# A change to a kernel

A Trainium2 kernel in raw Bass. Each change is traced through the code before it is run; then its result is given, and at the end why.

## The inputs

From the reference program:

~~~python
D_MODEL = 1024
BATCH = 1
SEQ = 512
DEPTH = 2
GRID_W = 64
CTX_LEN = 256
EPS = 1e-6
F_GROUPS = 4
F_GROUP_DIM = D_MODEL // 16
F_WIDTH = F_GROUPS * F_GROUP_DIM
M_HEADS = 4
M_HEAD_DIM = 3 * D_MODEL // 32
M_WIDTH = M_HEADS * M_HEAD_DIM
M_CHUNK = 64
K_CONV = 5
A_HEADS = 4
A_NOPE = 64
A_ROPE = 32
A_V = 3 * D_MODEL // 32
A_WIDTH = A_HEADS * A_V
Q_LORA = D_MODEL // 4
KV_LORA = D_MODEL // 8
Q_BLOCK = 128
ROPE_THETA = 10000.0
MLP_HIDDEN = 4 * D_MODEL
IN_WIDTHS = (F_WIDTH, M_WIDTH, M_WIDTH, M_WIDTH, M_WIDTH, 4 * M_HEADS, Q_LORA, KV_LORA, A_ROPE)
IN_WIDTH = F_WIDTH + 4 * M_WIDTH + 4 * M_HEADS + Q_LORA + KV_LORA + A_ROPE
MIX_WIDTH = F_WIDTH + M_WIDTH + A_WIDTH
HEAD_DIM = 64
A_Q_HEADS = 8
A_KV_HEADS = 2
B_GROUPS = ((128, 1), (512, 4), (2048, 16))
B_HEADS = 4
N_B = len(B_GROUPS)
D_FF = 4 * D_MODEL
A_Q_W = A_Q_HEADS * HEAD_DIM
A_KV_W = A_KV_HEADS * HEAD_DIM
B_W = B_HEADS * HEAD_DIM
IN_W = sum(IN_SIZES)
_drawn_inputs = setup_inputs
def setup_inputs(seed=0):
    out = dict(first_inputs(seed))
    for name, value in second_inputs(seed + 1).items():
        if name != "x":
            out[name + "_2"] = value
    return out
def setup_inputs(seed=0):
    import zlib
    import numpy as np
    out = dict(_drawn_inputs(seed))
    spreads = {}
    factors = {'g_norm1': 8.0,
     'g_norm2': 4.667,
     'g_mlstm': 8.0,
     'g_q_norm': 8.0,
     'g_kv_norm': 8.0,
     'g_final': 3.007,
     'g_mix_2': 4.308,
     'q_norm_a_2': 8.0,
     'k_norm_a_2': 8.0,
     'q_norm_b_2': 8.0,
     'k_norm_b_2': 8.0}
    for name, (base, spread) in spreads.items():
        noise = np.random.default_rng([zlib.crc32(name.encode()), seed]).standard_normal(out[name].shape)
        drawn = base * np.exp(spread * noise) if base else spread * noise
        out[name] = __import__('jax').numpy.asarray(drawn.astype(out[name].dtype))
    for name, factor in factors.items():
        out[name] = (out[name] * factor).astype(out[name].dtype)
    return out
~~~

## The kernel

This version passes the check below. Parts that the changes do not touch are left out, as marked.

~~~python
from contextlib import ExitStack, contextmanager
import concourse.bass as bass
from concourse import mybir
P = 128
D = 1024
KC = D // P
S = 512
C = 256
T_ALL = S + C
NT = S // P
NTC = T_ALL // P
EPS = 1e-6
MH, MD = 4, 96
NOPE, ROPE, AV = 64, 32, 96
FG = 64
HID = 4096
GRP = 512
# ... lines 18 to 20 left out
HEADW = 2 * QS * 2 + KS + VS
PCOLS = 128
# ... lines 23 to 31 stand in the diff
ACT = mybir.ActivationFunctionType
AX = mybir.AxisListType
class Tally:
    def __init__(self, engine, name, per_pass):
        self.e, self.name, self.per_pass = engine, name, per_pass
        self.count, self.frames, self.tile, self.path = {}, [], 0, ()
    def _value(self, key):
        value = self.count.get(key, 0)
        for i, per in self.frames:
# ... lines 41 to 43 left out
    def next(self, key, k=1):
        self.count[key] = self.count.get(key, 0) + k
        return self._value(key)
# ... lines 47 to 49 left out
    def loop(self, n, name):
        where = (self.name, *self.path, name)
        per = self.per_pass.get(where, {})
        start = dict(self.count)
        tile = self.tile
        with self.e.Fori(0, n) as i:
            self.frames.append((i, per))
            self.path = (*self.path, name)
            yield i
            self.path = self.path[:-1]
# ... lines 60 to 65 stand in the diff
def segments(n):
    return [(0, S)] if n == S else [(0, S), (S, n)]
def program(nc, io, per_pass):
    with ExitStack() as ctx:
        def sb(name, shape, dt=F32):
            return ctx.enter_context(nc.sbuf_tensor(name, shape, dt))
        def sem(name):
            return ctx.enter_context(nc.semaphore(name))
        x = sb("x", [P, KC, T_ALL])
        h_hi = sb("h_hi", [P, KC, T_ALL], F32R)
        h_lo = sb("h_lo", [P, KC, T_ALL], F32R)
# ... lines 77 to 79 left out
        w_lo = [sb(f"w_lo{i}", [P, TILE], F32R) for i in range(2)]
        raw = [sb(f"raw{i}", [P, TILE]) for i in range(2)]
        arena = sb("arena", [P, ARENA])
# ... lines 83 to 91 stand in the diff
        eps = sb("eps", [P, 1])
        small = sb("small", [P, 80])
        pp = [ctx.enter_context(nc.psum_tensor(f"pair{i}", [P, PAIR_COLS], F32)) for i in range(4)]
        H32, U32 = h_hi[:].bitcast(F32), u_hi[:].bitcast(F32)
# ... lines 96 to 98 left out
        def area(off, *shape, parts=P):
            n = 1
            for s in shape:
                n *= s
            assert off + n <= ARENA, (off, shape)
            v = arena[0:parts, off:off + n]
            if len(shape) == 2:
                v = v.rearrange("p (a b) -> p a b", b=shape[1])
            if len(shape) == 3:
                v = v.rearrange("p (a b c) -> p a b c", b=shape[1], c=shape[2])
            return v
# ... lines 110 to 112 left out
        tile_used = sem("tile_used")
        job_act = sem("job_for_act")
        job_dve = sem("job_for_dve")
        pair_free = [sem(f"pair_free{i}") for i in range(4)]
        phase = sem("phase_done")
        phase_seen = sem("phase_seen")
        own_act = sem("own_act")
# ... lines 120 to 126 stand in the diff
        act_pe = sem("act_pe")
        dve_act = sem("dve_act")
        dve_pe = sem("dve_pe")
# ... lines 130 to 137 left out
        sq_free = sem("square_free")
# ... lines 139 to 145 left out
        y_done = sem("y_scaled")
        yt_free = sem("y_transposed_free")
# ... lines 148 to 154 stand in the diff
        n_t = [area((4 + i) * T_ALL, T_ALL) for i in range(2)]
        n_f = [area((6 + i) * T_ALL, T_ALL) for i in range(2)]
        m_r = [area((8 + i) * T_ALL, T_ALL) for i in range(2)]
# ... lines 158 to 166 stand in the diff
        emc = area(984, NTC, 36)
        va = area(1200, NTC, MH, MD + 1)
# ... lines 169 to 299 left out
        S_PAIR = (1, 0, 1, 0, 1, 0)
        @block.sync
# ... lines 302 to 307 stand in the diff
                    sp.wait_ge(w_lo_done, t.next(w_lo_done))
                    sp.dma_start(raw[slot][:], io["wt"][i * 2 + slot]).then_inc(raw_in[slot], 16)
            for slot in range(2):
                sp.wait_ge(raw_in[slot], 16 * (n_tiles // 2))
            sp.wait_ge(phase, N_PHASES * 4)
            sp.dma_start(io["out"], x[:, :, 0:S]).then_inc(out_done, 16)
            sp.wait_ge(out_done, 16)
        @block.tensor
# ... lines 316 to 322 stand in the diff
                pe.wait_ge(phase, t.next(phase, 4))
                pe.sem_inc(phase_seen, 1)
            def take_pair(p):
                pe.wait_ge(pair_free[p], t.next(pair_free[p]))
            def pair_read(p):
                pe.wait_ge(pair_free[p], t.now(pair_free[p], 1))
# ... lines 329 to 335 left out
            def feature_job(w, kc, rows, c0, m, width, rhs, n, p, signal, k_wait=None):
                take_pair(p)
                for k in range(kc):
                    if k_wait:
                        k_wait(k)
                    for i, (a, b) in enumerate(passes(w, rhs)):
                        for lo, hi in segments(n):
                            mm = pe.matmul(pp[p][0:m, lo:hi], a[0:rows, k * width + c0:k * width + c0 + m],
                                           b[0:rows, k, lo:hi], start=(k == 0 and i == 0),
                                           stop=(k == kc - 1 and i == 2))
                mm.then_inc(signal, 1)
            def plain_job(p, parts, signal):
                take_pair(p)
                for out, a, b, first, last in parts:
                    mm = pe.matmul(out, a, b, start=first, stop=last)
                mm.then_inc(signal, 1)
            U, H = (u_hi, u_lo), (h_hi, h_lo)
            def token_job(w, c0, m, width, toks, p, signal):
                take_pair(p)
                for at, tok in toks:
                    for k in range(KC):
                        for i, (a, b) in enumerate(passes(H, w)):
# ... lines 358 to 380 stand in the diff
                    w = tile()
                    if j == 0:
                        pair_read(0)
                        pair_read(1)
                    for c in range(per_tile):
# ... lines 386 to 410 stand in the diff
                nt = n // P
# ... lines 412 to 521 left out
            def mla(n):
# ... lines 523 to 537 left out
                for h in range(MH):
# ... lines 539 to 546 left out
                    for i in range(NTC):
                        at = i * AV if i < 3 else S + (i - 3) * AV
                        mm = pe.matmul(pp[1][:, at:at + AV], a_ckv[:, i * P:(i + 1) * P],
                                       a_hw[:, 4 * QS + KS:HEADW], start=True, stop=True)
                    mm.then_inc(job_act, 1)
                    pair_read(0)
                    pair_read(1)
                    pe.wait_ge(dve_pe, t.next(dve_pe))
# ... lines 555 to 579 stand in the diff
                for j in range(4):
                    rope_chunks(1, 1, P, True)
# ... lines 582 to 600 left out
            def gates():
# ... lines 602 to 607 left out
                for _ in range(4):
                    w = tile()
                    for c in range(2):
                        take_pair(c)
                        for out, ks in ((0, range(4)), (S, range(4, 6))):
                            for k in ks:
                                for i, (a, b) in enumerate(passes(w, (u6_hi, u6_lo))):
                                    mm = pe.matmul(pp[c][:, out:out + S], a[:, k * 256 + c * P:k * 256 + (c + 1) * P],
                                                   b[:, k, :], start=(k == ks[0] and i == 0),
                                                   stop=(k == ks[-1] and i == 2))
                        mm.then_inc(tile_used if c else job_dve, 1)
                barrier()
                for _ in range(4):
                    w = tile()
# ... lines 622 to 645 stand in the diff
            t = Tally(act, "act", per_pass)
            for p in range(4):
                act.sem_inc(pair_free[p], 1)
            def barrier():
                act.drain().then_inc(phase, 1)
                act.wait_ge(phase, t.next(phase, 4))
                act.sem_inc(phase_seen, 1)
            def finish(ins, *signals):
                ins.then_inc(own_act, 1)
                act.wait_ge(own_act, t.next(own_act))
                for s in signals:
                    act.sem_inc(s, 1)
            def split():
                slot = t.tile % 2
                t.tile += 1
                act.wait_ge(raw_in[slot], t.next(raw_in[slot], 16))
                act.wait_ge(tile_used, t.next("split"))
                act.activation(w_hi[slot][:], raw[slot][:], ACT.Copy).then_inc(w_hi_done, 1)
            def job(last=False):
                if last:
                    act.wait_ge(tile_used, t.now("split", 1))
                else:
                    act.wait_ge(job_act, t.next(job_act))
            def rsqrt_mean(out, psum, width, p, to=act_dve):
# ... lines 670 to 704 stand in the diff
                            job(last=c == 1)
# ... lines 706 to 716 stand in the diff
                    act.activation(f_pf[:, c, 0:n], pp[c][:, 0:n], ACT.Copy).then_inc(pair_free[c], 1)
                for c in range(2):
                    job()
                    act.activation(u_hi[:, c, 0:n], pp[c][:, 0:n], ACT.Copy).then_inc(act_dve, 1)
# ... lines 721 to 797 left out
            def mla(n, layer):
# ... lines 799 to 815 left out
                for h in range(MH):
                    job()
                    act.activation(a_kt[0:64, :], pp[0][0:64, 0:T_ALL], ACT.Copy).then_inc(pair_free[0], 1)
                    job()
                    act.activation(a_vh[:, 0:3, :].rearrange("p a b -> p (a b)"), pp[1][:, 0:288], ACT.Copy)
                    act.activation(a_vh[:, 3:6, :].rearrange("p a b -> p (a b)"), pp[1][:, S:S + 288], ACT.Copy)\
                       .then_inc(pair_free[1], 1)
# ... lines 823 to 830 stand in the diff
                        split()
                    job(last=closes and i % per_tile == per_tile - 1)
                    act.wait_ge(rope_done, t.next(rope_done) + (1 if count == 1 else 0))
                    act.activation(r_qg[i % 2], pp[i % 2][:, 0:S], ACT.Copy,
                                   scale=prm[:, col + i:col + i + 1]).then_inc(act_pool, 1)
                    act.activation(r_sq[i % 2], pp[i % 2][:, 0:S], ACT.Square).then_inc(pair_free[i % 2], 1)
                product(0)
                for i in range(count):
                    if i + 1 < count:
                        product(i + 1)
# ... lines 841 to 847 stand in the diff
                    job(last=i == 1)
                    act.activation(g_va[:, 2 * i:2 * i + 2, :].rearrange("p a b -> p (a b)"), pp[i][:, 0:256], ACT.Copy)\
                       .then_inc(pair_free[i], 1)
# ... lines 851 to 866 left out
            def gates():
# ... lines 868 to 875 left out
                for i in range(4):
                    split()
                    for c in range(2):
# ... lines 879 to 910 stand in the diff
            t = Tally(dve, "dve", per_pass)
            dve.sem_inc(w_lo_done, 2)
            dve.sem_inc(sq_free, 2)
            dve.sem_inc(decay_free, 2)
            dve.sem_inc(num_free, 1)
            dve.sem_inc(yt_free, 1)
            dve.sem_inc(rope_done, 2)
            def barrier():
                dve.drain().then_inc(phase, 1)
                dve.wait_ge(phase, t.next(phase, 4))
                dve.sem_inc(phase_seen, 1)
            def finish(ins, *signals):
                ins.then_inc(own_dve, 1)
                dve.wait_ge(own_dve, t.next(own_dve))
                for s in signals:
                    dve.sem_inc(s, 1)
            def split():
                slot = t.tile % 2
                t.tile += 1
                t.next("split")
                dve.wait_ge(w_hi_done, t.next(w_hi_done))
                dve.tensor_tensor(w_lo[slot][:], raw[slot][:], w_hi[slot][:].bitcast(F32), ALU.subtract)\
                   .then_inc(w_lo_done, 1)
            def job(last=False):
                if last:
                    dve.wait_ge(tile_used, t.now("split", 1))
                else:
# ... lines 938 to 998 stand in the diff
                            dve.wait_ge(hid_hi, t.next(hid_hi))
                            dve.wait_ge(hid_full, t.next(hid_full) + 2)
                            dve.tensor_tensor(u_lo[:, 2 * half + c, 0:n], m_f[c][:, 0:n], U32[:, 2 * half + c, 0:n],
                                              ALU.subtract).then_inc(hid_lo, 1)
                    for half in range(2):
# ... lines 1004 to 1012 stand in the diff
                    dve.tensor_copy(f_v[:, i, :], pp[i % 2][:, 0:512]).then_inc(pair_free[i % 2], 1)
                for c in range(2):
                    heard()
                    dve.tensor_tensor(u_lo[:, c, 0:n], pp[c][:, 0:n], U32[:, c, 0:n], ALU.subtract)\
                       .then_inc(pair_free[c], 1)
                out_proj(n, 1, 8)
            def mlstm(n):
# ... lines 1020 to 1026 left out
                F, B_ = slice(0, 32), slice(32, 36)
# ... lines 1028 to 1138 left out
                        dve.tensor_scalar(nbc[:, c:c + 1], mxc[:, c:c + 1], -u["scale"], None, ALU.mult)\
# ... lines 1140 to 1151 left out
            def mla(n):
# ... lines 1153 to 1172 left out
                for h in range(MH):
# ... lines 1174 to 1176 left out
                    dve.tensor_tensor(a_t1, pp[0][0:96, 0:S], a_cos, ALU.mult).then_inc(pair_free[0], 1)
                    job()
# ... lines 1179 to 1185 stand in the diff
                    if (i + 1) % per_tile == 0 and i + 1 < count:
                        split()
                    job()
                    finish(dve.tensor_tensor(r_tm[i % 2], pp[3][:, 0:S], b_sin, ALU.mult), pair_free[3])
                    dve.wait_ge(pool_dve, t.next(pool_dve))
                    finish(dve.tensor_tensor(r_tm[i % 2], r_tm[i % 2], r_qc, ALU.add))
# ... lines 1192 to 1198 stand in the diff
                    attend(pair_units("gqa"), gqa_dest(j))
# ... lines 1200 to 1207 left out
            def gates():
# ... lines 1209 to 1217 left out
                for i in range(4):
                    split()
                    for c in range(2):
# ... lines 1221 to 1227 left out
                        dve.tensor_tensor(h_lo[:, j, 0:S], a, H32[:, j, 0:S], ALU.subtract)
                barrier()
                for i in range(4):
# ... lines 1231 to 1259 stand in the diff
            t = Tally(pool, "pool", per_pass)
            pool.sem_inc(hid_full, 2)
            pool.sem_inc(hid_lo, 2)
            def barrier():
# ... lines 1264 to 1277 stand in the diff
            def mlstm(n):
# ... lines 1279 to 1282 left out
                for a in range(2):
                    pool.memset(pad[a][:, 0:2], 0.0)
                    pool.memset(pad[a][:, 258:260], 0.0)
                    ins = pool.memset(pad[a][:, 772:774], 0.0)
                ins.then_inc(pool_dve, 1)
                for h in range(MH):
# ... lines 1289 to 1293 left out
                    for j in range(NTC):
# ... lines 1295 to 1297 left out
                        for d in range(2):
                            diag = spans(j, d, ctx_q)[1]
                            sign = 1 if d == 0 else -1
                            ins = pool.affine_select(out=dec[d][j % 2][:, diag:diag + P], in_=negm_b[d][:, diag:diag + P],
# ... lines 1302 to 1304 left out
            def rope_chunks(count, slots):
                for i in range(count):
                    pool.wait_ge(act_pool, t.next(act_pool))
                    pool.wait_ge(rope_done, t.next(rope_done) + 1)
                    pool.tensor_tensor(r_qc, r_qg[i % slots], b_cos, ALU.mult).then_inc(pool_dve, 1)
            pool.memset(ones[:], 1.0)
            pool.memset(eps[:], EPS)
# ... lines 1312 to 1329 stand in the diff
                pool.wait_ge(const_in["dilated"], t.next("dilated", 32))
                rope_chunks(12, 2)
# ... lines 1332 to 1339 stand in the diff
    k = w.shape[0] // rows
    t = np.zeros((P, TILE), w.dtype)
    t[:rows, :k * w.shape[1]] = w.reshape(k, rows, -1).transpose(1, 0, 2).reshape(rows, -1)
# ... lines 1343 to 1353 left out
    tiles = []
# ... lines 1355 to 1418 left out
    f4 = np.float32
# ... lines 1420 to 1435 left out
    fconst = np.concatenate(parts + [fb], 1).astype(f4)
# ... lines 1437 to 1448 left out
        (np.concatenate([np.cos(v) for v in (a16[0], a16[0], a16[1], a16[1])]),
         np.concatenate([-np.sin(a16[0]), np.sin(a16[0]), -np.sin(a16[1]), np.sin(a16[1])]),
         np.arange(64).reshape(2, 2, 16)[:, ::-1].reshape(-1)),
# ... lines 1452 to 1456 left out
        for half in range(2):
# ... lines 1458 to 1466 left out
    return dict(fconst=fconst, mrope=mrope, brope=brope, mask=mask.reshape(P, -1), ident=np.eye(P, dtype=f4))
B_COLS = 2 * P + 2 * S
def _pack(a):
    import numpy as np
    f4 = np.float32
    out = _constants()
    out["wt"] = _weights(a)
    def cols(v):
        return v.reshape(-1, P).T
    x = np.concatenate([a["x"][0], a["ctx"][0]], 0)
    out["xt"] = np.ascontiguousarray(x.T.reshape(KC, P, T_ALL).transpose(1, 0, 2).reshape(P, -1))
# ... lines 1478 to 1484 stand in the diff
        i = l % 2
        b, w = (a["b_mod"], a["w_mod"]) if first else (a["b_ada_2"], a["w_ada_2"])
        g1, g2 = (a["g_norm1"], a["g_norm2"]) if first else (a["g_mix_2"], a["g_mlp_2"])
        c0, c1 = (a["c"][0], a["c_ctx"]) if first else (a["c_2"][0], a["c_2"][0])
        prm[l, :, PB:PB + 48] = cols(b[i])
# ... lines 1490 to 1496 stand in the diff
            bg = a["b_gates"][i].reshape(2, 2, MH)
            for d in range(2):
                prm[l, 32 * d:32 * d + MH, PBI] = bg[d, 0]
# ... lines 1500 to 1508 left out
        else:
            prm[l, :, PQA] = np.tile(a["q_norm_a_2"][i], 2)
            prm[l, :, PKA] = np.tile(a["k_norm_a_2"][i], 2)
# ... lines 1512 to 1518 stand in the diff
    io = {k: nc.dram_tensor(f"in_{k}_dram", v.shape, F32, kind="ExternalInput").ap() for k, v in arrays.items()}
    io["out"] = nc.dram_tensor("out_dram", _OUT, F32, kind="ExternalOutput").ap()
# ... lines 1521 to 1533 left out
~~~

## The check

Each version is built for the chip and then run in the instruction-level simulator with its race detector on. The run must end, and the outputs must be finite and agree with the reference within bounds. A version can fail by a data race, a semaphore race, a deadlock, NaN or inf, wrong values, a read of memory that it has not written, or a refusal by the build. The simulator fills memory that was never written with NaN and refuses most reads of bytes that still belong to an earlier tile. The race detector takes semaphore waits and drains, with what follows from them, as order. Queue order serves between TensorE's matmuls and transposes, except in the row-tile case below; on another engine it does not order a compute instruction's write after an earlier compute instruction's read, whatever the distance. It also counts as data races, when nothing orders them, two engines on one PSUM bank and 32-partition quadrant, reads included; two matmuls from different row tiles of one tiling mode into one bank and quadrant; and two Pool instructions in which different Q7 cores both read or both write the same 16 partitions, the cores being counted from each operand's start partition. A wait on an engine's compute instruction covers its earlier compute instructions. Most reads of SBUF or PSUM bytes last written under another tensor's name are refused, padding included.

## Change 1, to the kernel above

~~~diff
--- before.py
+++ after.py
@@ -23,9 +23,10 @@
 NEG = -1e30
 PB, PG1, PG2, PGQ, PGKV, PBI, PBF, PCONV, PGM = 0, 48, 56, 64, 66, 67, 68, 69, 109
 PQA, PKA, PQB = 64, 65, 66
-MODT = 12
+MODT = 24
+MOD_FIRST, MOD_RING = 6, 3
 ARENA = 15360
-N_PHASES = 1 + 2 * 8 + 1 + 2 * 9 + 1
+N_PHASES = 1 + 2 * 5 + 1 + 2 * 6 + 1
 F32 = mybir.dt.float32
 F32R = mybir.dt.float32r
 ALU = mybir.AluOpType
@@ -60,6 +61,7 @@
             self.frames.pop()
         assert (self.tile - tile) % 2 == 0, where
         step = {k: v - start.get(k, 0) for k, v in self.count.items() if v != start.get(k, 0)}
+        assert per in ({}, step), where
         self.per_pass[where] = step
         for k, v in step.items():
             self.count[k] += (n - 1) * v
@@ -83,9 +85,7 @@
         ident = sb("ident", [P, P])
         ones = sb("ones", [P, P])
         prm = sb("prm", [P, PCOLS])
-        cvec = sb("cvec", [P, KC, 2])
-        cexp = sb("cexp", [P, KC, 2])
-        cact = sb("cact", [P, KC, 2])
+        cact = sb("cact", [P, 4, KC, 2])
         mod = sb("mod", [P, 48, 2])
         gain = sb("gain", [P, 2, KC, 2])
         gfin = sb("gfin", [P, KC])
@@ -120,7 +120,7 @@
         own_dve = sem("own_dve")
         own_pool = sem("own_pool")
         const_in = {n: sem(f"const_in_{n}") for n in ("start", "fourier", "mla", "gqa", "dilated", "prm")}
-        mod_in = [sem(f"mod_in{i}") for i in range(3)]
+        mod_in = [sem(f"mod_in{i}") for i in range(MOD_FIRST)]
         mod_used = sem("mod_used")
         act_dve = sem("act_dve")
         act_pool = sem("act_pool")
@@ -148,7 +148,13 @@
         head_w = sem("head_weights_in")
         out_done = sem("out_done")
         x_in = sem("x_in")
-        mod_tile = [area(i * KC * 512, KC, 512) for i in range(3)]
+        x_done = sem("x_chunk_final")
+        h_ready = sem("h_chunk_ready")
+        t_even = sem("x_scaled_even")
+        mod_first = [area(i * KC * 256, KC, 256) for i in range(MOD_FIRST)]
+        mod_ring = [area(12 * T_ALL + i * KC * 256, KC, 256) for i in range(MOD_RING)]
+        cvec = area(MOD_FIRST * KC * 256, 4, KC, 2)
+        cexp = area(MOD_FIRST * KC * 256 + 4 * KC * 2, 4, KC, 2)
         n_sq = [area(i * T_ALL, T_ALL) for i in range(2)]
         n_acc = area(2 * T_ALL, T_ALL)
         n_r = area(3 * T_ALL, T_ALL)
@@ -158,9 +164,9 @@
         m_f = [area((10 + i) * T_ALL, T_ALL) for i in range(2)]
         f_pf = area(0, 2, T_ALL)
         f_v = area(1536, NTC, 512)
-        f_c = area(4608, 2, NT, S)
-        f_cc = area(8704, 2, 2, C)
-        f_b = area(9728, 256)
+        f_c = area(8 * T_ALL, 2, NT, S)
+        f_cc = area(8 * T_ALL + 2 * NT * S, 2, 2, C)
+        f_b = area(8 * T_ALL + 2 * NT * S + 4 * C, 256)
         F_CONST = 2 * NT * S + 2 * 2 * C + 256
         g_negm = area(0, T_ALL, parts=36)
         ac = area(768, NTC, 36)
@@ -302,6 +308,13 @@
         def _(sp):
             t = Tally(sp, "sp", per_pass)
             sp.dma_start(x[:].rearrange("p a b -> p (a b)"), io["xt"]).then_inc(x_in, 16)
+            with t.loop(MODT // MOD_FIRST, "mod") as i:
+                for s in range(MOD_FIRST):
+                    used = t.next(mod_used)
+                    if s % 2 == 0:
+                        sp.wait_ge(mod_used, used)
+                        sp.dma_start(mod_first[s].rearrange("p a b -> p (a b)"), io["modw"][i * MOD_FIRST + s])\
+                          .then_inc(mod_in[s], 16)
             n_tiles = io["wt"].shape[0]
             with t.loop(n_tiles // 2, "tiles") as i:
                 for slot in range(2):
@@ -316,7 +329,7 @@
         def _(pe):
             t = Tally(pe, "pe", per_pass)
             pe.sem_inc(tile_used, 2)
-            pe.sem_inc(mod_used, 3)
+            pe.sem_inc(mod_used, MOD_FIRST)
             pe.sem_inc(pv_done, 2)
             def barrier():
                 pe.drain().then_inc(phase, 1)
@@ -358,23 +371,26 @@
                             mm = pe.matmul(pp[p][:, at:at + m], a[:, k, tok], b[:, k * width + c0:k * width + c0 + m],
                                            start=(k == 0 and i == 0), stop=(k == KC - 1 and i == 2))
                 mm.then_inc(signal, 1)
-            def mod_phase():
-                barrier()
+            def mod_products(layer, slots, i):
+                for s, w in enumerate(slots):
+                    pe.wait_ge(mod_in[s], t.next(mod_in[s], 16))
+                    for c in range(2):
+                        for k in range(KC):
+                            mm = pe.matmul(pp[3][:, bass.ds(i * (4 * len(slots)) + (S + s * 4 + c * 2), 2)],
+                                           w[:, k, c * P:(c + 1) * P], cact[:, layer, k, :],
+                                           start=(k == 0), stop=(k == KC - 1))
+                    mm.then_inc(mod_used, 1)
+            def first_mod():
                 pe.wait_ge(dve_pe, t.next(dve_pe))
                 pe.sem_inc(phase_seen, 1)
-                with t.loop(MODT // 3, "mod") as i:
-                    for s in range(3):
-                        pe.wait_ge(mod_in[s], t.next(mod_in[s], 16))
-                        for c in range(4):
-                            for k in range(KC):
-                                mm = pe.matmul(pp[3][:, bass.ds(i * 24 + (S + s * 8 + c * 2), 2)],
-                                               mod_tile[s][:, k, c * P:(c + 1) * P], cact[:, k, :],
-                                               start=(k == 0), stop=(k == KC - 1))
-                        mm.then_inc(mod_used, 1)
+                with t.loop(MODT // MOD_FIRST, "mod") as i:
+                    mod_products(0, mod_first, i)
             def norm(n):
                 barrier()
                 pe.wait_ge(dve_pe, t.next(dve_pe))
                 plain_job(0, [(pp[0][:, a:b], ones[:], n_acc[:, a:b], True, True) for a, b in segments(n)], job_act)
+            def h_wait(k):
+                pe.wait_ge(h_ready, t.next(h_ready))
             def out_proj(kc, rows, n, tiles, per_tile, c_wide):
                 j = 0
                 for _ in range(tiles):
@@ -386,25 +402,29 @@
                         feature_job(w, kc, rows, c * P, P, c_wide, U, n, j % 2,
                                     tile_used if c == per_tile - 1 else job_dve)
                         j += 1
-            def mlp_group(n):
-                for _ in range(2):
+            def mlp_group(n, layer, i, first_group):
+                for half in range(2):
                     w = tile()
                     for c in range(2):
-                        feature_job(w, KC, P, c * P, P, 256, H, n, c, tile_used if c else job_act)
+                        feature_job(w, KC, P, c * P, P, 256, H, n, c, tile_used if c else job_act,
+                                    h_wait if first_group and half == c == 0 else None)
                 for half in range(2):
                     w = tile()
                     for c in range(4):
                         first = (lambda k: pe.wait_ge(hid_lo, t.next(hid_lo) + 2)) if half == 0 and c == 0 else None
                         feature_job(w, 4, P, c * P, P, 512, U, n, c % 2, tile_used if c == 3 else job_dve, first)
-            def mlp(n):
-                barrier()
-                with t.loop(HID // GRP, "mlp"):
-                    mlp_group(n)
+                if layer < 3:
+                    mod_products(layer + 1, mod_ring, i)
+            def mlp(n, layer):
+                mlp_group(n, layer, 0, True)
+                with t.loop(HID // GRP - 2, f"mlp{layer}") as i:
+                    mlp_group(n, layer, i + 1, False)
+                mlp_group(n, layer, HID // GRP - 1, False)
             def fourier(n):
-                barrier()
                 w = tile()
                 for c in range(2):
-                    feature_job(w, KC, P, c * P, P, 256, H, n, c, tile_used if c else job_act)
+                    feature_job(w, KC, P, c * P, P, 256, H, n, c, tile_used if c else job_act,
+                                None if c else h_wait)
                 pair_read(0)
                 pair_read(1)
                 pe.wait_ge(const_in["fourier"], t.next("fourier", 16))
@@ -555,25 +575,26 @@
                     attend(head_units(n // P, a_qt, a_kt, a_vh, 96 ** -0.5, AV, True, a_p, a_pt, a_y))
                 pe.wait_ge(yt_free, t.now(yt_free, 1))
                 out_proj(MH, 96, n, 2, 4, 512)
-            def rope_chunks(count, per_tile, width, closes):
+            def rope_chunks(count, per_tile, width, closes, k_wait=None):
                 w = [None]
                 def product(i):
                     if i % per_tile == 0:
                         w[0] = tile()
                     last = closes and i % per_tile == per_tile - 1
-                    feature_job(w[0], KC, P, (i % per_tile) * P, P, width, H, S, i % 2, tile_used if last else job_act)
+                    feature_job(w[0], KC, P, (i % per_tile) * P, P, width, H, S, i % 2, tile_used if last else job_act,
+                                k_wait if i == 0 else None)
                 product(0)
                 for i in range(count):
                     if i + 1 < count:
                         product(i + 1)
                     pair_read(i % 2)
+                    if k_wait:
+                        pe.wait_ge(const_in["gqa"], t.next("gqa", 16))
                     plain_job(2, [(pp[2][:, 0:S], b_blk, r_sq[i % 2], True, True)], job_act)
                     plain_job(3, [(pp[3][:, 0:S], b_perm, r_qg[i % 2], True, True)], job_dve)
                 return w[0]
             def gqa():
-                barrier()
-                pe.wait_ge(const_in["gqa"], t.next("gqa", 16))
-                w = rope_chunks(1, 1, 256, False)
+                w = rope_chunks(1, 1, 256, False, h_wait)
                 for i in range(2):
                     toks = [(a * P, slice((2 * i + a) * P, (2 * i + a + 1) * P)) for a in range(2)]
                     token_job(w, P, P, 256, toks, i, tile_used if i else job_act)
@@ -622,24 +643,23 @@
                     for c in range(2):
                         feature_job(w, KC, P, c * P, P, 256, H, S, c, tile_used if c else job_dve)
             barrier()
+            first_mod()
             for layer in range(2):
                 n = T_ALL if layer == 0 else S
-                mod_phase()
                 norm(T_ALL)
                 fourier(n)
                 mlstm(n)
                 mla(n)
                 norm(n)
-                mlp(n)
+                mlp(n, layer)
             norm(S)
-            with t.loop(2, "layer"):
-                mod_phase()
+            for layer in range(2, 4):
                 norm(S)
                 gqa()
                 dilated()
                 gates()
                 norm(S)
-                mlp(S)
+                mlp(S, layer)
             barrier()
         @block.scalar
         def _(act):
@@ -670,35 +690,51 @@
                 finish(act.activation(out, psum, ACT.Ln, bias=eps[0:out.shape[0], 0:1], scale=1.0 / width),
                        *([pair_free[p]] if p is not None else []))
                 act.activation(out, out, ACT.Exp, scale=-0.5).then_inc(to, 1)
-            def mod_phase(layer):
-                barrier()
-                act.dma_start(prm[:], io["prm"][layer]).then_inc(const_in["prm"], 16)
-                act.dma_start(cvec[:].rearrange("p a b -> p (a b)"), io["cv"][layer]).then_inc(const_in["prm"], 16)
-                act.wait_ge(const_in["prm"], t.next("prm", 32))
-                act.activation(cexp[:], cvec[:], ACT.Exp, scale=-1.0).then_inc(act_dve, 1)
-                with t.loop(MODT // 3, "mod") as i:
-                    for s in range(3):
-                        act.wait_ge(mod_used, t.next(mod_used))
-                        act.dma_start(mod_tile[s].rearrange("p a b -> p (a b)"),
-                                      io["modw"][layer * MODT + (i * 3 + s)]).then_inc(mod_in[s], 16)
-            def norm(n, which=None):
-                barrier()
+            def load_mod(layer, slots, i, s):
+                act.dma_start(slots[s].rearrange("p a b -> p (a b)"),
+                              io["modw"][i * len(slots) + (layer * MODT + s)]).then_inc(mod_in[s], 16)
+            def first_mod():
+                act.dma_start(prm[:], io["prm"][0]).then_inc(const_in["prm"], 16)
+                act.wait_ge(const_in["start"], 48)
+                act.activation(cexp, cvec, ACT.Exp, scale=-1.0).then_inc(act_dve, 1)
+                with t.loop(MODT // MOD_FIRST, "mod") as i:
+                    for s in range(MOD_FIRST):
+                        used = t.next(mod_used)
+                        if s % 2:
+                            act.wait_ge(mod_used, used)
+                            load_mod(0, mod_first, i, s)
+            def square(j, n):
+                act.wait_ge(x_done, t.next(x_done))
+                act.wait_ge(sq_free, t.next(sq_free))
+                act.activation(n_sq[j % 2][:, 0:n], x[:, j, 0:n], ACT.Square).then_inc(act_dve, 1)
+            def norm(n, which=None, fresh=False, early=None):
+                if fresh:
+                    for j in range(KC):
+                        square(j, n)
+                barrier()
+                if early:
+                    early()
+                job()
+                if which is None:
+                    rsqrt_mean(n_r[:, 0:n], pp[0][:, 0:n], D, 0)
+                    return
+                finish(act.activation(n_r[:, 0:n], pp[0][:, 0:n], ACT.Ln, bias=eps[:, 0:1], scale=1.0 / D), pair_free[0])
+                finish(act.activation(n_r[:, 0:n], n_r[:, 0:n], ACT.Exp, scale=-0.5), act_dve, act_pool)
                 for j in range(KC):
-                    act.wait_ge(sq_free, t.next(sq_free))
-                    act.activation(n_sq[j % 2][:, 0:n], x[:, j, 0:n], ACT.Square).then_inc(act_dve, 1)
-                job()
-                rsqrt_mean(n_r[:, 0:n], pp[0][:, 0:n], D, 0)
-                if which is None:
-                    return
-                for j in range(KC):
-                    act.wait_ge(dve_act, t.next(dve_act))
+                    if j % 2:
+                        act.wait_ge(dve_act, t.next(dve_act))
+                    else:
+                        act.wait_ge(t_even, t.next(t_even))
                     for s, (a, b) in enumerate(segments(n)):
                         ins = act.activation(h_hi[:, j, a:b], n_t[j % 2][:, a:b], ACT.Identity,
                                              bias=mod[:, 24 * which + j, s:s + 1], scale=gain[:, which, j, s:s + 1])
                     ins.then_inc(act_dve, 1)
-            def mlp(n):
-                barrier()
-                with t.loop(HID // GRP, "mlp"):
+            def mlp(n, layer):
+                def group(i, last):
+                    if layer < 3:
+                        for s in range(MOD_RING):
+                            act.wait_ge(mod_used, t.next(mod_used) + MOD_FIRST - MOD_RING)
+                            load_mod(layer + 1, mod_ring, i, s)
                     for half in range(2):
                         split()
                         for c in range(2):
@@ -706,11 +742,20 @@
                             act.wait_ge(hid_full, t.next(hid_full))
                             finish(act.activation(m_r[c][:, 0:n], pp[c][:, 0:n], ACT.Relu), pair_free[c])
                             act.activation(u_hi[:, 2 * half + c, 0:n], m_r[c][:, 0:n], ACT.Square).then_inc(hid_hi, 1)
-                    split()
-                    split()
+                    for half in range(2):
+                        split()
+                        if last and layer < 3:
+                            for c in range(4):
+                                square(4 * half + c, n)
+                if layer < 3:
+                    act.dma_start(prm[:], io["prm"][layer + 1]).then_inc(const_in["prm"], 16)
+                group(0, False)
+                with t.loop(HID // GRP - 2, f"mlp{layer}") as i:
+                    group(i + 1, False)
+                group(HID // GRP - 1, True)
+            def fourier_constants():
+                act.dma_start(arena[:, 8 * T_ALL:8 * T_ALL + F_CONST], io["fconst"]).then_inc(const_in["fourier"], 16)
             def fourier(n):
-                barrier()
-                act.dma_start(arena[:, 4608:4608 + F_CONST], io["fconst"]).then_inc(const_in["fourier"], 16)
                 split()
                 for c in range(2):
                     job(last=c == 1)
@@ -823,8 +868,10 @@
                     if h + 1 < MH:
                         act.dma_start(a_hw, io["headw"][layer * MH + h + 1]).then_inc(head_w, 16)
                     attend(head_units(n // P, a_qt, a_kt, a_vh, 96 ** -0.5, AV, True, a_p, a_pt, a_y), mla_dest(h, n))
-                split()
-                split()
+                for i in range(2):
+                    split()
+                    for c in range(4):
+                        square(4 * i + c, n)
             def rope_chunks(count, per_tile, col, closes):
                 def product(i):
                     if i % per_tile == 0:
@@ -841,7 +888,6 @@
                     job()
                     rsqrt_mean(r_r[i % 2], pp[2][:, 0:S], 64, 2)
             def gqa():
-                barrier()
                 act.dma_start(arena[:, 0:B0], io["brope"][0]).then_inc(const_in["gqa"], 16)
                 rope_chunks(1, 1, PKA, False)
                 for i in range(2):
@@ -879,32 +925,33 @@
                         act.wait_ge(dve_act, t.next(dve_act))
                         act.activation(h_hi[:, 2 * i + c, 0:S], mx_f[2 * c], ACT.Copy).then_inc(act_dve, 1)
                 barrier()
-                for _ in range(4):
+                for i in range(4):
                     split()
+                    square(2 * i, S)
+                    square(2 * i + 1, S)
             act.dma_start(ident[:], io["ident"]).then_inc(const_in["start"], 16)
             act.dma_start(gfin[:], io["gfin"]).then_inc(const_in["start"], 16)
-            act.wait_ge(const_in["start"], 32)
+            act.dma_start(cvec.rearrange("p a b c -> p (a b c)"), io["cv"]).then_inc(const_in["start"], 16)
             act.wait_ge(x_in, 16)
+            barrier()
+            first_mod()
             split()
-            barrier()
             for layer in range(2):
                 n = T_ALL if layer == 0 else S
-                mod_phase(layer)
-                norm(T_ALL, 0)
+                norm(T_ALL, 0, fresh=layer == 0, early=fourier_constants)
                 fourier(n)
                 mlstm(n)
                 mla(n, layer)
                 norm(n, 1)
-                mlp(n)
+                mlp(n, layer)
             norm(S)
-            with t.loop(2, "layer") as layer:
-                mod_phase(layer + 2)
-                norm(S, 0)
+            for layer in range(2, 4):
+                norm(S, 0, fresh=layer == 2)
                 gqa()
                 dilated()
                 gates()
                 norm(S, 1)
-                mlp(S)
+                mlp(S, layer)
             barrier()
         @block.vector
         def _(dve):
@@ -938,61 +985,78 @@
                     dve.wait_ge(job_dve, t.next(job_dve))
             def heard(k=1):
                 dve.wait_ge(act_dve, t.next(act_dve, k))
-            def residual(j, n, p, which):
+            def residual(j, n, p, which, squares=False):
                 for s, (a, b) in enumerate(segments(n)):
                     ins = dve.scalar_tensor_tensor(x[:, j, a:b], pp[p][:, a:b], mod[:, 16 + 24 * which + j, s:s + 1],
                                                    x[:, j, a:b], ALU.mult, ALU.add)
-                ins.then_inc(pair_free[p], 1)
-            def out_proj(n, tiles, per_tile):
+                if not squares:
+                    ins.then_inc(pair_free[p], 1)
+                    return
+                finish(ins, pair_free[p], x_done)
+                if j:
+                    add_square(j - 1, n)
+                if j == KC - 1:
+                    add_square(j, n)
+            def add_square(j, n):
+                heard()
+                if j == 0:
+                    ins = dve.tensor_copy(n_acc[:, 0:n], n_sq[0][:, 0:n])
+                else:
+                    ins = dve.tensor_tensor(n_acc[:, 0:n], n_acc[:, 0:n], n_sq[j % 2][:, 0:n], ALU.add)
+                finish(ins, sq_free, *([dve_pe] if j == KC - 1 else []))
+            def out_proj(n, tiles, per_tile, squares=False):
                 j = 0
                 for _ in range(tiles):
                     split()
                     for c in range(per_tile):
                         job(last=c == per_tile - 1)
-                        residual(j, n, j % 2, 0)
+                        residual(j, n, j % 2, 0, squares)
                         j += 1
-            def mod_phase():
-                barrier()
+            def first_mod():
                 heard()
-                finish(dve.tensor_scalar(cexp[:], cexp[:], 1.0, None, ALU.add))
-                finish(dve.reciprocal(cexp[:], cexp[:]))
-                dve.tensor_tensor(cact[:], cvec[:], cexp[:], ALU.mult).then_inc(dve_pe, 1)
-                dve.wait_ge(mod_used, t.next(mod_used, MODT) + 3)
+                finish(dve.tensor_scalar(cexp, cexp, 1.0, None, ALU.add))
+                finish(dve.reciprocal(cexp, cexp))
+                dve.tensor_tensor(cact[:], cvec, cexp, ALU.mult).then_inc(dve_pe, 1)
+                set_mod()
+            def set_mod():
+                dve.wait_ge(const_in["prm"], t.next("prm", 16))
+                dve.wait_ge(mod_used, t.next(mod_used, MODT) + MOD_FIRST)
                 finish(dve.tensor_tensor(mod[:], pp[3][:, S:S + 96].rearrange("p (a b) -> p a b", b=2),
                                          prm[:, PB:PB + 48].unsqueeze(2).to_broadcast([P, 48, 2]), ALU.add))
                 for which, col in ((0, PG1), (1, PG2)):
                     dve.scalar_tensor_tensor(gain[:, which], mod[:, 24 * which + 8:24 * which + 16, :], 1.0,
                                              prm[:, col:col + 8].unsqueeze(2).to_broadcast([P, 8, 2]), ALU.add, ALU.mult)
-            def norm(n, which=None):
-                barrier()
-                for j in range(KC):
-                    heard()
-                    if j == 0:
-                        ins = dve.tensor_copy(n_acc[:, 0:n], n_sq[0][:, 0:n])
-                    else:
-                        ins = dve.tensor_tensor(n_acc[:, 0:n], n_acc[:, 0:n], n_sq[j % 2][:, 0:n], ALU.add)
-                    finish(ins, sq_free, *([dve_pe] if j == KC - 1 else []))
+            def norm(n, which=None, fresh=False):
+                if fresh:
+                    for j in range(KC):
+                        if which == 0 and t.count.get("first", 0) == 0:
+                            dve.sem_inc(x_done, 1)
+                        add_square(j, n)
+                    t.count["first"] = 1
+                barrier()
                 heard()
                 if which is None:
                     for j in range(KC):
-                        dve.scalar_tensor_tensor(x[:, j, 0:n], x[:, j, 0:n], gfin[:, j:j + 1], n_r[:, 0:n],
-                                                 ALU.mult, ALU.mult)
+                        finish(dve.scalar_tensor_tensor(x[:, j, 0:n], x[:, j, 0:n], gfin[:, j:j + 1], n_r[:, 0:n],
+                                                        ALU.mult, ALU.mult), x_done)
                     return
                 def scaled(j):
                     finish(dve.tensor_tensor(n_t[j % 2][:, 0:n], x[:, j, 0:n], n_r[:, 0:n], ALU.mult), dve_act)
-                scaled(0)
+                scaled(1)
                 for j in range(KC):
-                    if j + 1 < KC:
-                        scaled(j + 1)
+                    if j % 2 == 0:
+                        dve.wait_ge(t_even, t.next(t_even))
+                        if j:
+                            scaled(j + 1)
                     for s, (a, b) in enumerate(segments(n)):
                         ins = dve.tensor_scalar(n_f[j % 2][:, a:b], n_t[j % 2][:, a:b], gain[:, which, j, s:s + 1],
                                                 mod[:, 24 * which + j, s:s + 1], ALU.mult, ALU.add)
                     finish(ins)
                     heard()
-                    dve.tensor_tensor(h_lo[:, j, 0:n], n_f[j % 2][:, 0:n], H32[:, j, 0:n], ALU.subtract)
-            def mlp(n):
-                barrier()
-                with t.loop(HID // GRP, "mlp"):
+                    dve.tensor_tensor(h_lo[:, j, 0:n], n_f[j % 2][:, 0:n], H32[:, j, 0:n], ALU.subtract)\
+                       .then_inc(h_ready, 1)
+            def mlp(n, layer):
+                def group(last):
                     for half in range(2):
                         split()
                         for c in range(2):
@@ -1004,9 +1068,14 @@
                         split()
                         for c in range(4):
                             job(last=c == 3)
-                            residual(4 * half + c, n, c % 2, 1)
+                            residual(4 * half + c, n, c % 2, 1, last and layer < 3)
+                group(False)
+                with t.loop(HID // GRP - 2, f"mlp{layer}"):
+                    group(False)
+                group(True)
+                if layer < 3:
+                    set_mod()
             def fourier(n):
-                barrier()
                 split()
                 for i in range(n // P):
                     job()
@@ -1179,7 +1248,7 @@
                     finish(dve.tensor_tensor(a_t2, pp[1][0:96, 0:S], a_sin, ALU.mult), pair_free[1])
                     dve.tensor_tensor(a_qt[:, 0:S], a_t1, a_t2, ALU.add).then_inc(dve_pe, 1)
                     attend(head_units(n // P, a_qt, a_kt, a_vh, 96 ** -0.5, AV, True, a_p, a_pt, a_y), mla_dest(h, n))
-                out_proj(n, 2, 4)
+                out_proj(n, 2, 4, squares=True)
             def rope_chunks(count, per_tile, dests):
                 split()
                 for i in range(count):
@@ -1192,7 +1261,6 @@
                     heard()
                     dve.tensor_tensor(dests[i], r_tm[i % 2], r_r[i % 2], ALU.mult).then_inc(rope_done, 1)
             def gqa():
-                barrier()
                 rope_chunks(1, 1, [g_kt])
                 for j in range(4):
                     rope_chunks(1, 1, [g_qt])
@@ -1231,29 +1299,28 @@
                     split()
                     for c in range(2):
                         job(last=c == 1)
-                        residual(2 * i + c, S, c, 0)
-            dve.wait_ge(const_in["start"], 32)
+                        residual(2 * i + c, S, c, 0, squares=True)
+            dve.wait_ge(const_in["start"], 48)
             dve.wait_ge(x_in, 16)
+            barrier()
+            first_mod()
             split()
-            barrier()
             for layer in range(2):
                 n = T_ALL if layer == 0 else S
-                mod_phase()
-                norm(T_ALL, 0)
+                norm(T_ALL, 0, fresh=layer == 0)
                 fourier(n)
                 mlstm(n)
                 mla(n)
                 norm(n, 1)
-                mlp(n)
+                mlp(n, layer)
             norm(S)
-            with t.loop(2, "layer"):
-                mod_phase()
-                norm(S, 0)
+            for layer in range(2, 4):
+                norm(S, 0, fresh=layer == 2)
                 gqa()
                 dilated()
                 gates()
                 norm(S, 1)
-                mlp(S)
+                mlp(S, layer)
             barrier()
         @block.gpsimd
         def _(pool):
@@ -1264,14 +1331,25 @@
                 pool.drain().then_inc(phase, 1)
                 pool.wait_ge(phase, t.next(phase, 4))
                 pool.sem_inc(phase_seen, 1)
-            def mlp(n):
-                barrier()
-                with t.loop(HID // GRP, "mlp"):
+            def norm(n):
+                barrier()
+                pool.wait_ge(act_pool, t.next(act_pool))
+                for j in range(0, KC, 2):
+                    if j:
+                        pool.wait_ge(h_ready, t.next(h_ready, 2) - 1)
+                    pool.tensor_tensor(n_t[0][:, 0:n], x[:, j, 0:n], n_r[:, 0:n], ALU.mult).then_inc(t_even, 1)
+                t.next(h_ready, 2)
+            def mlp(n, layer):
+                def group():
                     for i in range(4):
                         pool.wait_ge(hid_hi, t.next(hid_hi))
                         pool.wait_ge(hid_lo, t.next(hid_lo))
                         pool.tensor_tensor(m_f[i % 2][:, 0:n], m_r[i % 2][:, 0:n], m_r[i % 2][:, 0:n], ALU.mult)\
                             .then_inc(hid_full, 1)
+                group()
+                with t.loop(HID // GRP - 2, f"mlp{layer}"):
+                    group()
+                group()
             def plus_one(v):
                 pool.wait_ge(act_pool, t.next(act_pool))
                 pool.tensor_scalar(v, v, 1.0, None, ALU.add).then_inc(pool_dve, 1)
@@ -1312,18 +1390,14 @@
             barrier()
             for layer in range(2):
                 n = T_ALL if layer == 0 else S
-                barrier()
-                barrier()
-                barrier()
+                norm(T_ALL)
                 mlstm(n)
                 barrier()
-                barrier()
-                mlp(n)
+                norm(n)
+                mlp(n, layer)
             barrier()
-            with t.loop(2, "layer"):
-                barrier()
-                barrier()
-                barrier()
+            for layer in range(2, 4):
+                norm(S)
                 pool.wait_ge(const_in["gqa"], t.next("gqa", 16))
                 rope_chunks(5, 1)
                 barrier()
@@ -1332,8 +1406,8 @@
                 barrier()
                 barrier()
                 barrier()
-                barrier()
-                mlp(S)
+                norm(S)
+                mlp(S, layer)
             barrier()
 def _w_tile(w, cols=None, rows=P):
     import numpy as np
@@ -1478,7 +1552,7 @@
     out["gfin"] = np.ascontiguousarray(cols(a["g_final"]))
     prm = np.zeros((4, P, PCOLS), f4)
     cv = np.zeros((4, P, KC, 2), f4)
-    modw = np.zeros((4 * MODT, P, KC * 512), f4)
+    modw = np.zeros((4 * MODT, P, KC * 256), f4)
     headw = np.zeros((2 * MH, P, HEADW), f4)
     for l in range(4):
         first = l < 2
@@ -1490,7 +1564,7 @@
         prm[l, :, PG1:PG1 + 8] = cols(g1[i])
         prm[l, :, PG2 if first else PG2:(PG2) + 8] = cols(g2[i])
         cv[l, :, :, 0], cv[l, :, :, 1] = cols(c0), cols(c1)
-        modw[l * MODT:(l + 1) * MODT] = w[i].reshape(KC, P, MODT, 512).transpose(2, 1, 0, 3).reshape(MODT, P, -1)
+        modw[l * MODT:(l + 1) * MODT] = w[i].reshape(KC, P, MODT, 256).transpose(2, 1, 0, 3).reshape(MODT, P, -1)
         if first:
             prm[l, :, PGQ:PGQ + 2] = cols(a["g_q_norm"][i])
             prm[l, :, PGKV] = a["g_kv_norm"][i]
@@ -1512,7 +1586,7 @@
             for g in range(3):
                 prm[l, :, PQB + 2 * g] = np.tile(a["q_norm_b_2"][i, g], 2)
                 prm[l, :, PQB + 2 * g + 1] = np.tile(a["k_norm_b_2"][i, g], 2)
-    out.update(prm=prm, cv=cv.reshape(4, P, -1), modw=modw, headw=headw)
+    out.update(prm=prm, cv=np.ascontiguousarray(cv.transpose(1, 0, 2, 3).reshape(P, -1)), modw=modw, headw=headw)
     return out
 _OUT = (P, KC, S)
 def build(nc, arrays, per_pass):
~~~

### Trace

1. The diff in its order.
   - Constants: MODT 24, MOD_FIRST 6, MOD_RING 3, N_PHASES 25. The tally gains an assert on `per`.
   - `cvec`/`cexp` move into `arena`, and `cact` holds four layers. There are six `mod_in`, plus `x_done`, `h_ready`, `t_even`. The fourier constants move to 8*T_ALL.
   - SP loads the even first-mod tiles and ACT the odd ones.
   - PE: `mod_products` into pp[3] from column S; `h_wait`; barriers dropped before fourier, mlp and gqa; mlp peeled; layers 2 and 3 unrolled.
   - ACT: ring loads, `square` moved before the norm barrier, `fourier_constants` issued early.
   - DVE: `residual(..., squares)`, `add_square`, `set_mod`, odd chunks of `n_t`.
   - Pool: `norm` makes the even chunks. Packing: `modw` by 256 columns, `cv` transposed.

2. Barriers. Pool per early layer had three, then mlstm's, one, one, and mlp's, 8 in all, so mlstm holds 2. The new count is norm 1, mlstm 2, one, norm 1 = 5. The later layers drop mod, gqa and mlp: 9 - 3 = 6. The sum 1+10+1+12+1 = 25 matches N_PHASES.

3. Does the first-mod arithmetic hold? `pe.sem_inc(mod_used, 6)`. Tile (i, s) waits for 6i+s+1. Its slot was last used by tile 6(i-1)+s, whose completion brings mod_used to 6i+s+1. First tile: 1 against 6. Last tile (3,5): 24, reached once 18 tiles are used. SP and ACT both call `next` for every s, so their counts agree. DVE waits for 24+6 = 30, the final value. Columns: i*24+s*4+c*2 reaches 94, two wide, 96 in all. Groups run one after another, so `start` clearing bits over the bank harms no open sum, as the Trainium skill's PSUM page describes the flag.

4. Ring: ACT waits `t.next(mod_used) + 3`. For layer 1 tile 25 this is 28, and 30 is present. Tile 28 waits for 31, which PE gives at the end of group 0. ACT then blocks at the start of group 1 until PE ends group 0. Does PE need a group 1 weight for that? No, `mod_products` needs only `mod_in`, already loaded. The last tile, 48, waits for 51, met by tile 45. Columns i*12+s*4+c*2 end at 94. The ring spans 9216 to 15360, exactly ARENA, above `m_f` (7680 to 9216).

5. Does anyone use pp[3] during mlp? Its jobs name pp[0] and pp[1], norm uses pp[0]. DVE reads pp[3] in `set_mod` after all 24 signals, and PE next reaches the norm barrier. No collision.

6. `prm` is overwritten at the start of mlp. Its readers, `set_mod`, rope scales and mlstm among them, lie before the norm barrier, which drains them. `set_mod` waits another 16 each layer, one DMA per layer. `mod` is rewritten after the last residual, which `finish` has covered; ACT's readers come after the next barrier.

7. Norm pipeline, T_ALL. ACT signals act_dve and act_pool after the finished Exp. DVE makes chunk 1, Pool chunk 0. Pool j=2 waits h_ready 1, j=4 waits 3, j=6 waits 5; the final `next` brings its count to 8. h_ready 1 follows DVE's finished `n_f` and ACT's `h_hi` through `heard`, so n_t[0] is free. DVE chunk 3 is written at j=2, after chunk 1's reads are finished and heard. dve_act: 1, 3, 5, 7 give four increments against four ACT waits; t_even likewise four, waited by both. An `n_f` rewrite at j=2 follows the own_dve wait of j=1, which covers the subtraction of j=0.

8. PE's h_wait takes 8 values in fourier or gqa and 8 in the first mlp group; `half == c == 0` is true only at zero. `h_lo` carries the increment and follows `h_hi`. Every later job result therefore implies the whole norm is done.

9. Is the dropped fourier barrier needed for the arena? `f_v` covers 1536 to 4608, over `n_acc`, `n_r` and `n_t`. DVE writes it after a PE job that waited h_ready 8, hence after the Pool read (t_even) and the ACT reads. `f_pf` lies on `n_sq`, whose readers ended before the barrier. The constants go to 6144..11520 after the barrier, while norm stays below 6144; PE waits `const_in["fourier"]`.

10. gqa: the DMA into arena[0:B0] falls on `n_sq` if B0 equals 1280; the line is left out. PE waits for it once before `b_blk`, Pool too. `r_qg` is written only after a product over all of H.

11. Squares before the barrier. ACT square(0) in layer 0 writes over mod_first[0]. It waits x_done, which DVE sends after `set_mod` saw 30, so PE has read everything. In mla, square(0) follows residual(0), whose job follows all attention matmuls; DVE's finish covers its own arena reads, and the out-projection reads only u. Gates have a barrier before that stage. In mlp `n_sq` and `n_acc` are clear of `m_r` and `m_f`.

12. Do squares deadlock? Tile four: ACT split waits behind square(3), needing x_done 4 and sq_free 4 (two initial, add_square 0 and 1). DVE sends x_done 4 in residual(3) before add_square(2), whose square(2) is already issuable. Then DVE `split` needs ACT's split, which comes after square(3). No cycle. At j=7 both remaining adds run, giving dve_pe once.

13. Fresh norms: layer 0 uses DVE's eight sem_inc; layer 2 uses the x_done sent by the final norm, with `first` already 1. Layers 1 and 3 take squares from the previous mlp with n = T_ALL and S, as their norms expect. Layer 3 ends without squares, and no norm follows.

14. Start: cvec sits at 12288, cexp at 12352, both above mod_first. ACT and DVE wait 48, the full sum of three DMAs. The packing (8,128,24,256) transposed gives tile t chunk 2t+c, as the columns assume. The new tally assert wants equal steps per path; the loops shown have equal steps.

15. The forecast is a pass. The riskiest access is ACT's `n_sq` write in the mla tail, closed by `act.wait_ge(x_done, t.next(x_done))`. Residual risk lies in hidden arena use around mlstm, mla and gqa.

Verdict before the run: it passes the check (chance of passing: 76 in 100).

### Result

The version passed the check.

## Why change 1 passed

A near version failed with a data race:

~~~text
RaceCondition: Single-core race (core 0)
READ(x) without proper synchronization with prior op WRITE(x) which is DVE instruction #2488, but this READ is only synchronized with DVE instructions through #2487. The current op is SDMA packets on HWDGE queue of SP (qSPDynamicHW) engines 0,1,2,3,4,5,6,7,8,9,10,11,12,13,14,15 (#243 on engine 0).
[cut]
~~~

From that version to this one:

~~~diff
--- before.py
+++ after.py
@@ -27,5 +27,5 @@
 MOD_FIRST, MOD_RING = 6, 3
 ARENA = 15360
-N_PHASES = 2 + 2 * 5 + 1 + 2 * 5
+N_PHASES = 1 + 2 * 5 + 1 + 2 * 6 + 1
 F32 = mybir.dt.float32
 F32R = mybir.dt.float32r
~~~

SP stores the output after `sp.wait_ge(phase, N_PHASES * 4)`. The change drops three barriers per layer, so this constant is where it could most easily break: no other wait of SP covers the last writes to `x`.

Each of four engines adds one to `phase` per barrier. The barriers number 1 at the start, 5 in each of two early layers, 1 in the middle norm, 6 in each of two later layers and 1 at the end: 25, so SP waits for 100. The last `x` writes, `residual(..., 1, ...)` in layer 3's `mlp`, precede DVE's final `dve.drain().then_inc(phase, 1)`.

The near version differs only in `N_PHASES = 2 + 2 * 5 + 1 + 2 * 5`, which is 23, so SP waits for 92. Barrier 23 is the one in layer 3's `gates` before its last four weight tiles, so the `phase` wait leaves out that output projection's residuals and all of `mlp`. SP's `w_lo_done` waits before the loads order some of these writes, but not the last residuals. The message fits: SP's read of `x` is ordered through DVE #2487 but not after the write #2488; which source line #2488 is, it does not say.

The deciding rule comes from the code and the check: the semaphore target must cover the drain behind the last write. The new early `square` reads and the Pool/DVE split of `n_t` are held by `x_done`, `sq_free`, `t_even` and `h_ready`.

On a chip. No chip run of this version is shown, and a pass in the simulator leaves that open.

The trace in hindsight. Step 2 decided it: it recounted 5 and 6 barriers per layer and 1+10+1+12+1 = 25 against `N_PHASES`, the very line the near version gets wrong. It did not say that SP's store hangs on that count, and step 15 named the `n_sq` write in the mla tail as riskiest instead. Step 2 inferred mlstm's 2 barriers from the old constant, since those lines are left out; the later layers' 9 can be counted in Pool's printed lines. Step 10 rested on an unprinted `B0`, and step 11 took part of the arena use in mla and gates unseen. The pass settles these doubts for the simulator only.

To carry over. When a change removes or adds barriers, recount them over all layers and compare with every constant that waits on their total, above all the wait before the output store, since too small a total releases the store while later writes are still due.
